# A change to a kernel

A Trainium2 kernel in Tile for eight cores. Each change is traced through the code before it is run; then its result is given, and at the end why.

## The inputs

From the reference program:

~~~python
D_MODEL = 2048
BATCH = 1
SEQ = 256
DEPTH = 1
GRID_W = 64
CTX_LEN = 256
EPS = 1e-6
N_BRANCH = 3
N_MOD = 6
N_HEADS = 16
N_KV_HEADS = 4
HEAD_DIM = 128
GROUP = N_HEADS // N_KV_HEADS
ROPE_PAIRS = HEAD_DIM // 4
ROPE_THETA = 10000.0
Q_BLOCK = 128
Q_WIDTH = N_HEADS * HEAD_DIM
KV_WIDTH = N_KV_HEADS * HEAD_DIM
LRU_WIDTH = D_MODEL
LRU_BLOCKS = 16
LRU_BLOCK = LRU_WIDTH // LRU_BLOCKS
LRU_CONV = 4
LRU_C = 8.0
SC_WIDTH = D_MODEL
SC_CONV = 3
PEER_HEADS = 8
PEER_NKEYS = 128
PEER_EXPERTS = PEER_NKEYS * PEER_NKEYS
PEER_QDIM = 256
PEER_TOPK = 16
PEER_BLOCK = 64
IN_SPLITS = (Q_WIDTH, KV_WIDTH, KV_WIDTH, LRU_WIDTH, LRU_WIDTH, SC_WIDTH, SC_WIDTH, SC_WIDTH, N_BRANCH * D_MODEL)
IN_WIDTH = Q_WIDTH + 2 * KV_WIDTH + 2 * LRU_WIDTH + 3 * SC_WIDTH + N_BRANCH * D_MODEL
kernel_name = 'hybrid_dit_gqa_rglru_shortconv_peer'
~~~

The reference program's inputs, by name, type and shape, before any split over the cores:

~~~text
x: bfloat16 [1, 256, 2048]
c: bfloat16 [1, 2048]
ctx: bfloat16 [1, 256, 2048]
c_ctx: bfloat16 [2048]
w_mod: bfloat16 [1, 2048, 12288]
b_mod: bfloat16 [1, 12288]
norm_mix: bfloat16 [1, 2048]
norm_ffn: bfloat16 [1, 2048]
w_in: bfloat16 [1, 2048, 19456]
q_norm: bfloat16 [1, 128]
k_norm: bfloat16 [1, 128]
lru_conv_w: bfloat16 [1, 4, 2048]
lru_conv_b: bfloat16 [1, 2048]
lru_wa: bfloat16 [1, 2, 16, 128, 128]
lru_ba: bfloat16 [1, 2, 2048]
lru_wx: bfloat16 [1, 2, 16, 128, 128]
lru_bx: bfloat16 [1, 2, 2048]
lru_lambda: bfloat16 [1, 2, 2048]
sc_conv_w: bfloat16 [1, 3, 2048]
sc_conv_b: bfloat16 [1, 2048]
w_o_attn: bfloat16 [1, 2048, 2048]
w_o_lru: bfloat16 [1, 2048, 2048]
w_o_sc: bfloat16 [1, 2048, 2048]
w_out: bfloat16 [1, 2048, 2048]
peer_wq: bfloat16 [1, 2048, 2048]
peer_k1: bfloat16 [1, 8, 128, 128]
peer_k2: bfloat16 [1, 8, 128, 128]
peer_u: bfloat16 [1, 16384, 2048]
peer_v: bfloat16 [1, 16384, 2048]
~~~

## The kernel

This version passes the check below. Parts that the changes do not touch are left out, as marked.

~~~python
import numpy as np
import concourse.bass as bass
from concourse import mybir
from concourse.kernels.custom_comms.mesh import (
    tile_mesh_allgather_device,
    tile_mesh_alltoall_device,
)
DT = mybir.dt
F32, F16, BF, U32 = DT.float32, DT.float16, DT.bfloat16, DT.uint32
ACT = mybir.ActivationFunctionType
ALU = mybir.AluOpType
AX = mybir.AxisListType
ALL = ("core_a", "core_b", "hbm")
GROUPS = [list(range(8))]
D = 2048
EPS = 1e-6
NEG = -3.0e38
def input_shard_spec():
    return {
# ... lines 20 to 28 left out
        "w_o_attn": (None, None, ALL),
        "w_o_lru": (None, None, ALL),
        "w_o_sc": (None, None, ALL),
# ... lines 32 to 39 left out
def rope_tables():
    inv = 10000.0 ** (-np.arange(32, dtype=np.float32) / 32)
    t = np.arange(256)
    ang = np.stack([(t // 64)[:, None] * inv, (t % 64)[:, None] * inv], 1).astype(np.float32)
    c, s = np.cos(ang), np.sin(ang)
    cc = np.stack([c, c], 2)
    ss = np.stack([-s, s], 2)
    tab = np.stack([cc, ss], 1).reshape(2, 128, 2, 128)
    return np.ascontiguousarray(tab.transpose(1, 2, 0, 3)).astype(np.float32)
def kernel(tc, ins, outs):
    nc = tc.nc
    ET = mybir.EngineType
    with (
# ... lines 53 to 65 stand in the diff
    ET = mybir.EngineType
    out = outs[0]
    pid = nc.sync.partition_id()
    V, S, P, T = nc.vector, nc.scalar, nc.gpsimd, nc.tensor
    c_rope = nc.inline_tensor(rope_tables(), name="c_rope")
    c_ident = nc.inline_tensor(np.eye(128, dtype=np.float32), name="c_ident")
    c_iota = nc.inline_tensor(np.tile(np.arange(128, dtype=np.float32), (128, 1)), name="c_iota")
    def ps(shape, dtype=F32, name="mm"):
        return pm.tile(shape, dtype, name=name, tag="mm")
    def pst(shape, dtype, name="tp"):
        return pt.tile(shape, dtype, name=name, tag="tp")
    def b8(shape, dtype=BF, name="b8"):
# ... lines 78 to 93 stand in the diff
                in_=view[256 * q : 256 * q + 256, :].rearrange("(k p) n -> p k n", p=128),
            )
        return t
    v128 = lambda ap: ap.rearrange("(k p) -> k p", p=128)
    ident = cst.tile([128, 128], F32, name="ident")
    S.dma_start(out=ident[:], in_=c_ident[:, :])
    rows1 = cst.tile([32, 128], BF, name="rows1")
    nc.sync.dma_start(out=rows1[0:16, :], in_=v128(ins["c"][0]))
    S.dma_start(out=rows1[16:32, :], in_=v128(ins["c_ctx"][:]))
    rows2 = cst.tile([28, 128], BF, name="rows2")
    nc.sync.dma_start(
        out=rows2[0:12, :],
        in_=ins["b_mod"][0].rearrange("(j r k p) -> r j k p", j=6, r=8, k=2)[bass.ds(pid, 1)].rearrange(
# ... lines 107 to 109 left out
    S.dma_start(out=rows2[12:28, :], in_=v128(ins["norm_mix"][0]))
    rows3 = cst.tile([7, 256], BF, name="rows3")
    P.dma_start(out=rows3[0:1, :], in_=ins["norm_ffn"][0:1, :])
    nc.sync.dma_start(
        out=rows3[1:7, :],
        in_=ins["b_mod"][0].rearrange("(j r c) -> r j c", j=6, r=8)[bass.ds(pid, 1)].rearrange("o j c -> (o j) c"),
    )
    rows = cst.tile([32, 128], BF, name="rows")
    smalls = {}
    r0 = 0
    def addrows(key, ap, n):
        nonlocal r0
        P.dma_start(out=rows[r0 : r0 + n, :], in_=ap)
        smalls[key] = r0
        r0 += n
    addrows("lam", ins["lru_lambda"][0].rearrange("w (k p) -> (w k) p", p=128), 4)
    addrows("ba", ins["lru_ba"][0].rearrange("w (k p) -> (w k) p", p=128), 4)
    addrows("bx", ins["lru_bx"][0].rearrange("w (k p) -> (w k) p", p=128), 4)
    addrows("cw", ins["lru_conv_w"][0].rearrange("w (k p) -> (w k) p", p=128), 8)
    addrows("cb", v128(ins["lru_conv_b"][0]), 2)
    addrows("sw", ins["sc_conv_w"][0].rearrange("w (k p) -> (w k) p", p=128), 6)
    addrows("sb", v128(ins["sc_conv_b"][0]), 2)
# ... lines 132 to 139 stand in the diff
        src = (ins["x"] if i < 2 else ins["ctx"])[0, (i % 2) * 128 : (i % 2) * 128 + 128, :]
        for q in range(2):
            nc.sync.dma_start(out=xr[:, q * 1024 : q * 1024 + 1024], in_=src[:, q * 1024 : q * 1024 + 1024])
        xrs.append(xr)
    win = ins["w_in"]
    def wcols(base, name):
        return wchunk(win[0, :, bass.ds(pid * 256 + base, 256)], name)
    kvoff = nc.sync.snap((pid // 2) * 128)
    load_x(0)
    load_x(1)
    load_mod(0)
    load_mod(1)
# ... lines 152 to 154 left out
    idb = cst.tile([128, 128], BF, name="idb")
# ... lines 156 to 162 left out
    colp = pst([128, 32], BF, "colp")
    T.transpose(colp[:], rows1[:], idb[0:32, 0:32])
# ... lines 165 to 168 left out
    V.scalar_tensor_tensor(sil[:], sil[:], 1.0, cc_[:], ALU.add, ALU.mult)
    s16 = cst.tile([128, 16, 2], F16, name="s16")
    V.tensor_scalar(s16[:], sil[:].rearrange("p (l k) -> p k l", l=2), 0.5, None, ALU.mult)
    colp2 = pst([128, 28], BF, "colp2")
    T.transpose(colp2[:], rows2[:], idb[0:28, 0:28])
# ... lines 174 to 185 left out
    def scale_x(i):
        V.tensor_scalar(rst[:, i : i + 1], ssq[:, i : i + 1], 1.0 / D, EPS, ALU.mult, ALU.add)
        P.tensor_tensor(rst[:, i : i + 1], rst[:, i : i + 1], mhalf[:, 0:1], ALU.pow)
        V.tensor_scalar(xns[i][:], xrs[i][:], rst[:, i : i + 1], None, ALU.mult)
    def transpose_x(i):
        for h in range(2):
            tp = pst([128, 8, 128], F16)
            for k in range(8):
                kt = h * 8 + k
                T.transpose(tp[:, k, :], xns[i][:, kt * 128 : kt * 128 + 128], id16[:])
# ... lines 196 to 198 left out
            else:
                S.activation(dst, tp[:], ACT.Copy)
    def modulate(l):
        for k in range(16):
# ... lines 203 to 206 left out
            elif k % 8 == 5 or (k % 4 == 1 and l == 1):
                P.tensor_scalar(h, h, a, b, ALU.mult, ALU.add)
            else:
                V.tensor_scalar(h, h, a, b, ALU.mult, ALU.add)
# ... lines 211 to 216 left out
    mp = ps([128, 2, 2, 2], F32, "mp01")
    def mod_first(j):
        for k in range(16):
            for i in range(2):
                T.matmul(
                    mp[:, j, i, :], wmod[j][:, k, i * 128 : i * 128 + 128], s16[:, k, :],
                    start=(j + k + i == 0), stop=(j + k + i == 17), skip_group_check=True,
# ... lines 224 to 229 left out
    for j in range(2):
        V.tensor_tensor(
            mine[:, :, j, :], mp[:, j, :, :], bm[:, j, :].unsqueeze(2).to_broadcast([128, 2, 2]), ALU.add
        )
    mall = cst.tile([128, 8, 2, 2, 2], F32, name="mall")
    tile_mesh_allgather_device(
# ... lines 236 to 238 left out
        "R p c -> S p R c",
        replica_groups=GROUPS,
    )
    colp3 = pst([128, 32], BF, "colp3")
    T.transpose(colp3[:, 0:r0], rows[0:r0, :], idb[0:r0, 0:r0])
    cols = cst.tile([128, 32], F32, name="cols")
    V.tensor_copy(cols[:, 0:r0], colp3[:, 0:r0])
    own = cst.tile([128, 2, 7], F32, name="own")
    colp4 = pst([128, 2, 8], BF, "colp4")
    for i in range(2):
        T.transpose(colp4[:, i, 0:7], rows3[:, i::2], idb[0:7, 0:7])
    V.tensor_copy(own[:], colp4[:, :, 0:7])
# ... lines 251 to 260 left out
    V.scalar_tensor_tensor(
# ... lines 262 to 264 left out
        nmc.unsqueeze(2).to_broadcast([128, 16, 2]),
        ALU.add,
# ... lines 267 to 273 left out
    V.scalar_tensor_tensor(sp[:, 0], sp[:, 0], 0.0, sp[:, 1], ALU.max, ALU.add)
    V.tensor_scalar(sp[:, 2], sp[:, 0], 4.0, None, ALU.mult)
    V.tensor_scalar(sp[:, 3], sp[:, 0], -4.0, None, ALU.mult)
    wkv = w8([128, 16, 256], BF, "wkv")
    for q in range(8):
        for j in range(2):
            nc.sync.dma_start(
                out=wkv[:, 2 * q : 2 * q + 2, j * 128 : j * 128 + 128],
                in_=win[0, 256 * q : 256 * q + 256, bass.ds(kvoff + (2048 + 512 * j), 128)].rearrange(
# ... lines 283 to 285 left out
    gains = cst.tile([128, 2, 128], BF, name="gains")
    nc.sync.dma_start(out=gains[:, 0, :], in_=ins["q_norm"][0:1, :].to_broadcast([128, 128]))
    nc.sync.dma_start(out=gains[:, 1, :], in_=ins["k_norm"][0:1, :].to_broadcast([128, 128]))
# ... lines 289 to 291 left out
    lw = cst.tile([128, 2, 2, 2, 128], BF, name="lw")
    for g, key in enumerate(("lru_wa", "lru_wx")):
        for d in range(2):
            nc.sync.dma_start(out=lw[:, g, d], in_=ins[key][0, d].rearrange("b c d -> c b d"))
    uTs = [None] * 8
    uns = [None] * 16
    def load_u(e):
        un = n4(BF, "un")
        uns[e] = un
        for q in range(4):
            nc.sync.dma_start(
                out=un[32 * q : 32 * q + 32, :].rearrange("p (e c) -> p e c", e=4),
                in_=ins["peer_u"][0, e * 128 : e * 128 + 128, q * 512 : q * 512 + 512].rearrange(
                    "(e p) c -> p e c", p=32
                ),
# ... lines 307 to 313 stand in the diff
            V.transpose(dst[:, :, 32 * eb : 32 * eb + 32], src[:, eb])
    W = {}
    def load_w(name, base):
# ... lines 317 to 324 stand in the diff
        for k in range(16):
            T.matmul(
                qkv[t][:, 0:256], hT[:, k, t * 128 : t * 128 + 128], wq_[:, k, :],
                start=(k == 0), stop=(k == 15),
            )
    transpose_x(2)
    transpose_x(3)
    modulate(1)
    junk = tmp.tile([128, 128], F32, name="junk")
    vt = cst.tile([128, 4, 128], F16, name="vt")
    qk16 = natp.tile([128, 4, 3, 128], F16, name="qk16", tag="n4")
    def kv_proj(t):
        for k in range(16):
            T.matmul(
# ... lines 339 to 341 left out
    def qk_stat(t):
        for h in (0, 1, 2) if t < 2 else (2,):
            S.activation(junk[:], qkv[t][:, h * 128 : h * 128 + 128], ACT.Square, accum_out=qss[:, t, h : h + 1])
        S.activation(vt[:, t, :], qkv[t][:, 384:512], ACT.Copy)
        V.tensor_scalar(qss[:, t], qss[:, t], 1.0 / 128, EPS, ALU.mult, ALU.add)
        P.tensor_tensor(qss[:, t], qss[:, t], mhalf[:, 0:3], ALU.pow)
    def qk_norm(t):
        if t < 2:
            qn = tmp.tile([128, 3, 128], F32, name="qn")
            ra = tmp.tile([128, 3, 128], F32, name="ra")
            for h in range(3):
                V.scalar_tensor_tensor(
                    qn[:, h], qkv[t][:, h * 128 : h * 128 + 128], qss[:, t, h : h + 1],
                    gains[:, 1 if h == 2 else 0, :], ALU.mult, ALU.mult,
                )
            qv = qn[:].rearrange("p h (a f x) -> p (h a) f x", a=2, f=2)
            rv = ra[:].rearrange("p h (a f x) -> p (h a) f x", a=2, f=2)
            sv = rope[:, 1, t].rearrange("p (a f x) -> p a f x", a=2, f=2)
            for h in range(3):
                for f in range(2):
                    V.tensor_tensor(
                        rv[:, 2 * h : 2 * h + 2, f, :], qv[:, 2 * h : 2 * h + 2, 1 - f, :], sv[:, :, f, :], ALU.mult
                    )
            V.tensor_tensor(qn[:], qn[:], rope[:, 0, t].unsqueeze(1).to_broadcast([128, 3, 128]), ALU.mult)
            V.tensor_tensor(qk16[:, t], qn[:], ra[:], ALU.add)
        else:
            V.scalar_tensor_tensor(
                qk16[:, t, 2], qkv[t][:, 256:384], qss[:, t, 2:3], gains[:, 1, :], ALU.mult, ALU.mult
            )
# ... lines 371 to 389 stand in the diff
        for l in range(2):
            for k in range(16):
                T.matmul(
                    a[:, l * 256 : l * 256 + 256], wl[:, k, i * 128 : i * 128 + 128], hTs[l][:, k, :],
# ... lines 394 to 401 stand in the diff
        uc = tmp.tile([128, 2, 256], F32, name="uc")
        V.tensor_scalar(uc[:], lp[:, :, 0:256], col("cw", i), col("cb", i), ALU.mult, ALU.add)
# ... lines 404 to 412 stand in the diff
        za = ps([128, 512], F32, "za")
# ... lines 414 to 428 stand in the diff
        qp = pst([128, 2, 256], F16, "qp")
        for h in range(2):
            for t in range(2):
                T.transpose(qp[:, h, t * 128 : t * 128 + 128], qk16[:, t, h, :], id16[:])
        V.tensor_copy(qT[:], qp[:])
        kp = pst([128, 512], F16, "kp")
        for t in range(4):
            T.transpose(kp[:, t * 128 : t * 128 + 128], qk16[:, t, 2, :], id16[:])
        S.activation(kTa[:], kp[:], ACT.Copy)
# ... lines 438 to 442 left out
    def scores(h, t):
        q = h * 2 + t
        s = ps([128, 512], F32, "s")
        T.matmul(s[:], qT[:, h, t * 128 : t * 128 + 128], kTa[:], start=True, stop=True)
        V.tensor_reduce(mx[:, q, 0:1], s[:], AX.X, ALU.max)
        V.tensor_scalar(mx[:, q, 1:2], mx[:, q, 0:1], -sc_, None, ALU.mult)
        p16 = p16s[q] = tmp.tile([128, 512], F16, name="p16")
# ... lines 450 to 453 left out
    def p_transpose(h, t):
        if t == 0:
            pTs[h] = tmp.tile([128, 4, 256], F16, name="pT")
        pp = pst([128, 4, 128], F16, "pp")
        for k in range(4):
            T.transpose(pp[:, k, :], p16s[h * 2 + t][:, k * 128 : k * 128 + 128], id16[:])
        V.tensor_copy(pTs[h][:, :, t * 128 : t * 128 + 128], pp[:])
    def attend(h):
        o = ps([128, 256], F32, "o")
        for k in range(4):
            T.matmul(o[:], vt[:, k, :], pTs[h][:, k, :], start=(k == 0), stop=(k == 3))
        S.activation(attT[:, h, :], o[:], ACT.Copy, scale=2.0 ** -7)
    def gather(dst, src, stream):
        tile_mesh_allgather_device(
            tc, dst[:].rearrange("p (r c) t -> p r c t", r=8), src[:], "R p c t -> S p R c t",
            replica_groups=GROUPS, stream=stream,
        )
    def proj_mm(w, name):
        a = ps([128, 2, 256], F32, name)
        for i in range(2):
            for k in range(16):
                T.matmul(a[:, i, :], w[:, k, i * 128 : i * 128 + 128], hT[:, k, :], start=(k == 0), stop=(k == 15))
# ... lines 476 to 530 stand in the diff
            S.activation(tt4[:, j], tt4[:, j], ACT.Sqrt, scale=0.25)
    hh = {}
    def recur(d, i):
        j = 2 * d + i
        V.tensor_tensor(tt4[:, j], tt4[:, j], ti4[:, j], ALU.mult)
        h_ = hh[d, i] = tmp.tile([128, 512], F32, name="hh")
        a, t = aa4[:, j], tt4[:, j]
        if d == 0:
            V.tensor_tensor_scan(h_[:, 256:512], a[:, 256:512], t[:, 256:512], 0.0, ALU.mult, ALU.add)
            V.tensor_tensor_scan(h_[:, 0:256], a[:, 0:256], t[:, 0:256], h_[:, 511:512], ALU.mult, ALU.add)
        else:
            V.tensor_tensor_scan(h_[:, ::-1], a[:, ::-1], t[:, ::-1], 0.0, ALU.mult, ALU.add)
# ... lines 543 to 551 stand in the diff
    for i in range(2):
        recur(0, i)
        recur(1, i)
        V.tensor_tensor(hl[:, i], hh[0, i][:, 0:256], hh[1, i][:, 0:256], ALU.add)
    V.scalar_tensor_tensor(lruT[:], hl[:], 2.0 ** -7, gg[:], ALU.mult, ALU.mult)
    lruA = b8([128, 16, 256], F16, "lruA")
    gather(lruA, lruT, "lru")
    iota = cst.tile([128, 128], F32, name="iota")
    nc.sync.dma_start(out=iota[:], in_=c_iota[:, :])
    kk = cst.tile([128, 2, 128], BF, name="kk")
    nc.sync.dma_start(out=kk[:, 0, :], in_=ins["peer_k1"][0, 0])
# ... lines 563 to 568 stand in the diff
        t = tmp.tile([128, 2, 256], F32, name="gt")
        S.activation(t[:], a[:], ACT.Tanh, scale=0.5)
        gt.append(t)
    mo = cst.tile([128, 4, 2], F32, name="mo")
    def mod_late(j):
        mp2 = pst([128, 2], F32, "mp2")
        for i in range(2):
            for k in range(16):
                T.matmul(
                    mp2[:, i : i + 1], wmod[j][:, k, i::2], s16[:, k, 0:1],
# ... lines 579 to 619 stand in the diff
    def gather_half(dst, src, t, stream):
        tile_mesh_allgather_device(
            tc, dst[:, t].rearrange("p (r c) t -> p r c t", c=2), src[:],
# ... lines 623 to 630 stand in the diff
                    T.matmul(
                        a[:, i, :], w[:, k, i * 128 : i * 128 + 128], src[:, k, tok[t]],
# ... lines 633 to 642 stand in the diff
        for t in range(2):
            T.transpose(xtp[:, i, t * 128 : t * 128 + 128], xown[:, t, i::2], idb[:])
    V.tensor_copy(xTo[:], xtp[:])
    kT = cst.tile([128, 2, 128], BF, name="kT")
    ktp = pst([128, 2, 128], BF, "ktp")
    for w in range(2):
        T.transpose(ktp[:, w, :], kk[:, w, :], idb[:])
    V.tensor_copy(kT[:], ktp[:])
    sh16 = cst.tile([128, 16], F16, name="sh16")
    V.tensor_copy(sh16[:], sha[:])
    qbp = pst([128, 2], F32, "qbp")
    for i in range(2):
        for k in range(16):
            T.matmul(
                qbp[:, i : i + 1], wpq[:, k, i * 128 : i * 128 + 128], sh16[:, k : k + 1],
                start=(k == 0), stop=(k == 15),
# ... lines 659 to 672 stand in the diff
    hown = [cst.tile([128, 2, 128], F16, name=f"hown{t}") for t in range(2)]
    hsh = [cst.tile([128, 2, 128], F16, name=f"hsh{t}") for t in range(2)]
    sqm = cst.tile([128, 2], F32, name="sqm")
    sqa = cst.tile([128, 2, 8], F32, name="sqa")
    r2 = cst.tile([128, 2], F32, name="r2")
    rbs = cst.tile([128, 2, 128], F32, name="rbs")
    q16 = cst.tile([128, 2, 256], F16, name="q16")
    rbp = {}
    def z_half(t):
        z = ps([128, 2, 128], F32, "z")
        for i in range(2):
            for k in range(16):
                T.matmul(z[:, i, :], wo[:, k, i::2], YA[:, t, k, :], start=(k == 0), stop=(k == 15))
        for i in range(2):
            V.scalar_tensor_tensor(x2[:, i, tok[t]], z[:, i, :], m2c[:, i : i + 1], xTo[:, i, tok[t]], ALU.mult, ALU.add)
        for i in range(2):
            V.tensor_scalar(hown[t][:, i], x2[:, i, tok[t]], a2c[:, i : i + 1], None, ALU.mult)
        gather_half(hA, hown[t], t, f"h{t}")
        sq = tmp.tile([128, 2, 128], F32, name="sq")
        S.activation(sq[:], x2[:, :, tok[t]], ACT.Square)
        sqp = pst([128, 1], F32, "sqp")
        for i in range(2):
            T.matmul(sqp[:], sq[:, i, :], ones[:], start=(i == 0), stop=(i == 1))
        V.tensor_copy(sqm[:, t : t + 1], sqp[:])
        tile_mesh_allgather_device(
            tc, sqa[:, t, :].unsqueeze(2), sqm[:, t : t + 1], "R p c -> S p R c",
            replica_groups=GROUPS, stream=("att", "sc")[t],
        )
    def rstd_half(t):
        V.tensor_reduce(r2[:, t : t + 1], sqa[:, t, :], AX.X, ALU.add)
        V.tensor_scalar(r2[:, t : t + 1], r2[:, t : t + 1], 2.0 ** -10 / D, EPS * 2.0 ** -10, ALU.mult, ALU.add)
        P.tensor_tensor(r2[:, t : t + 1], r2[:, t : t + 1], mhalf[:, 0:1], ALU.pow)
        r2b = tmp.tile([128, 128], F32, name="r2b")
        V.tensor_copy(r2b[:], r2[:, t : t + 1].to_broadcast([128, 128]))
        rb = pst([128, 128], F32, "rb")
        T.matmul(rb[:], r2b[:], ident[:], start=True, stop=True)
        hf = tmp.tile([128, 2, 128], F32, name="hf")
        for i in range(2):
            V.scalar_tensor_tensor(hf[:, i], x2[:, i, tok[t]], a2c[:, i : i + 1], rb[:], ALU.mult, ALU.mult)
            V.tensor_scalar(hsh[t][:, i], hf[:, i], mo[:, 1, i : i + 1], None, ALU.add)
        S.activation(rbs[:, t], rb[:], ACT.Copy)
        tile_mesh_allgather_device(
            tc, hP[:, t].rearrange("p (s c) t -> p s c t", s=8), hsh[t][:],
# ... lines 716 to 722 stand in the diff
            for k in range(16):
                T.matmul(
                    pq[:, i, :], wpq[:, k, i * 128 : i * 128 + 128], hA[:, t, k, :],
                    start=(k == 0), stop=(k == 15),
                )
        return pq
    def q_half(t, pq):
        qf = tmp.tile([128, 2, 128], F32, name="qf")
        V.tensor_tensor(qf[:], pq[:], rbs[:, t].unsqueeze(1).to_broadcast([128, 2, 128]), ALU.mult)
        for i in range(2):
            S.activation(q16[:, i, tok[t]], qf[:, i], ACT.Identity, bias=qb[:, i : i + 1])
        sp_ = ps([128, 2, 128], F32, "sp_")
        for w in range(2):
            T.matmul(sp_[:, w, :], q16[:, w, tok[t]], kT[:, w, :], start=True, stop=True)
# ... lines 737 to 750 stand in the diff
    pos = cst.tile([128, 2, 16], U32, name="pos")
    gs = cst.tile([128, 2, 4], F32, name="gs")
    ge = cst.tile([128, 2, 3, 16], F32, name="ge")
    rt = cst.tile([128, 2, 3, 16], F16, name="rt")
    io3 = b8([128, 128, 8], F16, "io3")
    def top16(vals, idx, src, scratch):
        V.max(vals[:, 0:8], src)
        V.max_index(idx[:, 0:8], vals[:, 0:8], src)
        V.match_replace(scratch, vals[:, 0:8], src, NEG)
        V.max(vals[:, 8:16], scratch)
        V.max_index(idx[:, 8:16], vals[:, 8:16], scratch)
    def route(t):
        ss = sss[t]
        s2 = tmp.tile([128, 256], F32, name="s2")
        for w in range(2):
            top16(v16[:, t, w], ix[:, t, w], ss[:, w, :], s2[:, 0:128])
        cand = tmp.tile([128, 16, 16], F32, name="cand")
        V.tensor_tensor(
            cand[:],
            v16[:, t, 0, :].unsqueeze(2).to_broadcast([128, 16, 16]),
            v16[:, t, 1, :].unsqueeze(1).to_broadcast([128, 16, 16]),
            ALU.add,
# ... lines 773 to 775 left out
    def gate_tanh(t):
        S.activation(ge[:, t, 0], vc[:, t], ACT.Tanh, bias=gs[:, t, 0:1], scale=0.5)
    def gate_norm(t):
        V.tensor_scalar(ge[:, t, 1], ge[:, t, 0], -1.0, 1.0, ALU.mult, ALU.add)
        V.reciprocal(ge[:, t, 1], ge[:, t, 1])
        V.scalar_tensor_tensor(ge[:, t, 2], ge[:, t, 0], 1.0, ge[:, t, 1], ALU.add, ALU.mult)
        V.tensor_reduce(gs[:, t, 1:2], ge[:, t, 2], AX.X, ALU.add)
        V.reciprocal(gs[:, t, 2:3], gs[:, t, 1:2])
        V.tensor_scalar(rt[:, t, 2, :], ge[:, t, 2], gs[:, t, 2:3], None, ALU.mult)
# ... lines 785 to 807 stand in the diff
        i = e % 2
        a = ps([128, 2, 128], F32, "act")
        for k in range(16):
            T.matmul(
# ... lines 812 to 820 stand in the diff
                nc.sync.dma_start(
                    out=v[:, i, q * 1024 : q * 1024 + 1024],
# ... lines 823 to 847 stand in the diff
            T.transpose(rtp[:, y, t * 128 : t * 128 + 128], rt[:, t, y, :], id16[:])
    rts = cst.tile([16, 3, 256], F16, name="rts")
    V.tensor_copy(rts[:], rtp[:])
    RT = cst.tile([128, 3, 32], F16, name="RT")
# ... lines 852 to 866 stand in the diff
    Ws = b8([128, 128, 32], F16, "Ws")
    ohs = []
    def one_hots(h):
# ... lines 870 to 876 stand in the diff
    def w_build(t4):
        wp = ps([128, 4, 128], F32, "wp")
        o0, o1 = ohs[t4 // 2]
        for q in range(4):
            t = (t4 % 2) * 4 + q
            T.matmul(wp[:, q, :], o1[:, :, t], o0[:, :, t], start=True, stop=True)
        S.activation(Ws[:, :, t4 * 4 : t4 * 4 + 4].rearrange("p i t -> p t i"), wp[:], ACT.Copy)
    one_hots(0)
    one_hots(1)
    trans_u(12)
    trans_u(13)
    u_mm(11)
    u_mm(12)
# ... lines 890 to 893 left out
    trans_u(14)
    trans_u(15)
    u_mm(13)
# ... lines 897 to 899 left out
    tile_mesh_alltoall_device(
# ... lines 901 to 903 left out
        replica_groups=GROUPS, stream="sc",
    )
    u_mm(14)
    u_mm(15)
    for e in range(16):
        V.tensor_tensor(
            AT[:, e, :].rearrange("p (r t) -> p r t", r=8),
            AT[:, e, :].rearrange("p (r t) -> p r t", r=8),
            Wr[:, :, e, :],
            ALU.mult,
        )
    def finish(t0, n, ob):
        op = pst([128, 256], BF, "op")
        for i in range(2):
            T.transpose(op[0:n, i * 128 : i * 128 + 128], ob[:, i, :], idb[:])
        fin = tmp.tile([128, 256], BF, name="fin")
        V.tensor_copy(
            fin[0:n].rearrange("t (p i) -> t i p", i=2), op[0:n].rearrange("t (i p) -> t i p", i=2)
# ... lines 922 to 928 stand in the diff
        ro = tmp.tile([128, 2, n], F32, name="ro")
        V.tensor_reduce(ro[:].rearrange("p i t -> p (i t)"), por[:].rearrange("p r c -> p c r"), AX.X, ALU.add)
        ob = tmp.tile([128, 2, n], BF, name="ob")
        for i in range(2):
            V.scalar_tensor_tensor(
                ob[:, i], ro[:, i], mo[:, 3, i : i + 1], x2[:, i, t0 : t0 + n], ALU.mult, ALU.add
# ... lines 935 to 952 stand in the diff
                S.activation(pob[:, 2 * s2_ : 2 * s2_ + 2], a[:], ACT.Copy)
            if s2_ == 1 and pend is not None:
                ob = reduce_out(*pend)
            if s2_ == 2 and pend is not None:
                finish(pend[0], pend[1], ob)
        por = b8([128, 8, 2 * n], BF, "por")
        tile_mesh_alltoall_device(tc, por[:], pob[:].rearrange("p s i t -> p s (i t)"), replica_groups=GROUPS)
        pend = (t0, n, por)
    ob = reduce_out(*pend)
    finish(pend[0], pend[1], ob)
~~~

## The check

Each version is built for the chip and then run in the instruction-level simulator with its race detector on. The run must end, and the outputs must be finite and agree with the reference within bounds. A version can fail by a data race, a semaphore race, a deadlock, NaN or inf, wrong values, a read of memory that it has not written, or a refusal by the build. The simulator fills memory that was never written with NaN and refuses most reads of bytes that still belong to an earlier tile. Tile gives a tile its slot at its first write; tiles of one tag take their slots in the order in which the code first writes them, while other ready work may be reordered; a deadlock over slots is found when the kernel is built.

## Change 1, to the kernel above

~~~diff
--- before.py
+++ after.py
@@ -53,13 +53,13 @@
         tc.sbuf_pool(name="cst", bufs=1) as cst,
         tc.sbuf_pool(name="wp", bufs=5) as wpool,
         tc.sbuf_pool(name="ap", bufs=5) as apool,
-        tc.sbuf_pool(name="uv", bufs=7) as uvpool,
+        tc.sbuf_pool(name="uv", bufs=1) as uvpool,
         tc.sbuf_pool(name="nat", bufs=4) as natp,
         tc.sbuf_pool(name="tmp", bufs=10) as tmpp,
         tc.psum_pool(name="pm", bufs=6) as pm,
         tc.psum_pool(name="pt", bufs=2) as pt,
     ):
-        with tc.manual_schedule(engines={ET.PE, ET.SP, ET.Activation, ET.DVE}):
+        with tc.manual_schedule(engines={ET.PE, ET.SP, ET.Activation, ET.DVE, ET.Pool}):
             body(tc, ins, outs, cst, wpool, apool, uvpool, natp, tmpp, pm, pt)
 def body(tc, ins, outs, cst, wpool, apool, uvpool, natp, tmpp, pm, pt):
     nc = tc.nc
@@ -78,16 +78,16 @@
         return apool.tile(shape, dtype, name=name, tag="b8")
     def w8(shape, dtype=BF, name="w8"):
         return wpool.tile(shape, dtype, name=name, tag="w8")
-    def uv8(shape, dtype=BF, name="uv8"):
-        return uvpool.tile(shape, dtype, name=name, tag="uv8")
+    def uv8(slot, shape, dtype=BF, name="uv8"):
+        return uvpool.tile(shape, dtype, name=name, tag=f"uv{slot}")
     def n4(dtype, name="n4"):
         return natp.tile([128, D], dtype, name=name, tag="n4")
     class tmp:
         @staticmethod
         def tile(shape, dtype, name="t2", **_):
             return tmpp.tile(shape, dtype, name=name, tag="t2")
-    def wchunk(view, name):
-        t = w8([128, 16, 256], BF, name)
+    def wchunk(view, name, slot=None):
+        t = w8([128, 16, 256], BF, name) if slot is None else uv8(slot, [128, 16, 256], BF, name)
         for q in range(8):
             nc.sync.dma_start(
                 out=t[:, 2 * q : 2 * q + 2, :],
@@ -132,8 +132,8 @@
     def col(key, k=0):
         return cols[:, smalls[key] + k : smalls[key] + k + 1]
     wmod = {}
-    def load_mod(j):
-        wmod[j] = wchunk(ins["w_mod"][0, :, bass.ds(pid * 256 + j * 2048, 256)], f"wm{j}")
+    def load_mod(j, slot=None):
+        wmod[j] = wchunk(ins["w_mod"][0, :, bass.ds(pid * 256 + j * 2048, 256)], f"wm{j}", slot)
     xrs = []
     def load_x(i):
         xr = n4(BF, f"x{i}")
@@ -307,7 +307,7 @@
             )
     def trans_u(e):
         if e % 2 == 0:
-            uTs[e // 2] = uv8([128, 8, 256], F32, "uT")
+            uTs[e // 2] = uv8((5, 6, 0, 1, 2, 4, 3, 5)[e // 2], [128, 8, 256], F32, "uT")
         dst = uTs[e // 2][:, :, (e % 2) * 128 : (e % 2) * 128 + 128]
         src = uns[e][:].bitcast(F32).rearrange("p (e h s j) -> p e s h j", e=4, h=2, s=8)
         for eb in range(4):
@@ -317,8 +317,8 @@
         W[name] = wcols(base, "w" + name)
     load_u(0)
     load_w("cg", 9216)
+    load_w("ux", 11264)
     load_u(1)
-    load_w("ux", 11264)
     load_w("bg", 7168)
     qkv = [ps([128, 512], F32, "qkv") for _ in range(4)]
     for t in range(2):
@@ -371,19 +371,19 @@
     kv_proj(0)
     qk_stat(0)
     kv_proj(1)
+    qk_stat(1)
     trans_u(0)
     qk_norm(0)
-    qk_stat(1)
     kv_proj(2)
     kv_proj(3)
-    trans_u(1)
-    qk_norm(1)
     qk_stat(2)
     qk_stat(3)
+    qk_norm(1)
+    load_mod(2, 3)
+    load_w("lg", 5120)
     load_u(2)
-    load_w("lg", 5120)
-    load_u(3)
     load_w("g0", 13312)
+    load_mod(3, 4)
     u16 = tmp.tile([128, 2, 2, 256], F16, name="u16")
     def l_proj(i):
         a = ps([128, 512], F32, "lps")
@@ -394,8 +394,8 @@
                     start=(k == 0), stop=(k == 15),
                 )
         lp = tmp.tile([128, 2, 259], F32, name="lp")
-        V.memset(lp[:, :, 0:2], 0.0)
-        V.memset(lp[:, :, 258:259], 0.0)
+        P.memset(lp[:, :, 0:2], 0.0)
+        P.memset(lp[:, :, 258:259], 0.0)
         S.activation(lp[:, :, 2:258], a[:].rearrange("p (s t) -> p s t", s=2), ACT.Copy)
         return lp
     def l_conv(i, lp):
@@ -404,9 +404,10 @@
         for w in (1, 2, 3):
             dst = u16[:, i] if w == 3 else uc[:]
             V.scalar_tensor_tensor(dst, lp[:, :, w : w + 256], col("cw", 2 * w + i), uc[:], ALU.mult, ALU.add)
-    aa4 = uv8([128, 4, 512], F32, "aa4")
-    tt4 = uv8([128, 4, 512], F32, "tt4")
-    ti4 = uv8([128, 4, 512], F32, "ti4")
+    aa4 = uv8(0, [128, 4, 512], F32, "aa4")
+    tt4 = uv8(1, [128, 4, 512], F32, "tt4")
+    ti4 = uv8(2, [128, 4, 512], F32, "ti4")
+    lth = {}
     def lru_gates(d, i):
         j = d * 2 + i
         uf = u16[:, i].rearrange("p s t -> p (s t)")
@@ -414,15 +415,19 @@
         T.matmul(za[:], lw[:, 0, d, i, :], uf, start=True, stop=True)
         zx = ps([128, 512], F32, "zx")
         T.matmul(zx[:], lw[:, 1, d, i, :], uf, start=True, stop=True)
-        th = tmp.tile([128, 512], F32, name="th")
+        th = lth[j] = tmp.tile([128, 512], F32, name="th")
         aa, tt, ti = aa4[:, j], tt4[:, j], ti4[:, j]
         S.activation(th[:], za[:], ACT.Tanh, bias=hba[:, j : j + 1], scale=0.5)
         S.activation(ti, zx[:], ACT.Tanh, bias=hba[:, 4 + j : 5 + j], scale=0.5)
         S.activation(aa, th[:], ACT.Exp, bias=sp[:, 3, j : j + 1], scale=sp[:, 3, j : j + 1])
         S.activation(tt, th[:], ACT.Tanh, bias=sp[:, 2, j : j + 1], scale=sp[:, 2, j : j + 1])
         S.activation(th[:], aa, ACT.Square)
+    def lru_drive(d, i):
+        j = d * 2 + i
+        uf = u16[:, i].rearrange("p s t -> p (s t)")
+        tt, ti = tt4[:, j], ti4[:, j]
         V.scalar_tensor_tensor(ti, ti, 1.0, uf, ALU.add, ALU.mult)
-        V.scalar_tensor_tensor(tt, th[:], 1.0, tt, ALU.add, ALU.mult)
+        V.scalar_tensor_tensor(tt, lth[j][:], 1.0, tt, ALU.add, ALU.mult)
     qT = cst.tile([128, 2, 256], F16, name="qT")
     kTa = cst.tile([128, 512], F16, name="kTa")
     def qk_transpose():
@@ -476,55 +481,57 @@
         return a
     def short_conv():
         cup = tmp.tile([128, 2, 258], F32, name="cup")
-        V.memset(cup[:, :, 0:1], 0.0)
-        V.memset(cup[:, :, 257:258], 0.0)
+        P.memset(cup[:, :, 0:1], 0.0)
+        P.memset(cup[:, :, 257:258], 0.0)
         V.tensor_tensor(cup[:, :, 1:257], ux[:], cgs[:], ALU.mult)
         cv = tmp.tile([128, 2, 256], F32, name="cv")
         for i in range(2):
-            V.tensor_scalar(cv[:, i], cup[:, i, 0:256], col("sw", i), col("sb", i), ALU.mult, ALU.add)
+            P.tensor_scalar(cv[:, i], cup[:, i, 0:256], col("sw", i), col("sb", i), ALU.mult, ALU.add)
             for w in (1, 2):
                 V.scalar_tensor_tensor(
                     cv[:, i], cup[:, i, w : w + 256], col("sw", 2 * w + i), cv[:, i], ALU.mult, ALU.add
                 )
         return cv
     lp0 = l_proj(0)
+    l_conv(0, lp0)
     qk_norm(2)
     qk_norm(3)
-    l_conv(0, lp0)
     lp1 = l_proj(1)
     lru_gates(0, 0)
+    l_conv(1, lp1)
+    cg = proj_mm(W["cg"], "cg")
+    trans_u(1)
     qk_transpose()
+    cgs = tmp.tile([128, 2, 256], F32, name="cgs")
+    S.activation(cgs[:], cg[:], ACT.Copy)
+    lru_drive(0, 0)
+    lru_gates(1, 0)
     scores(0, 0)
     scores(0, 1)
-    l_conv(1, lp1)
-    lru_gates(1, 0)
+    lru_drive(1, 0)
+    lru_gates(0, 1)
+    ux = proj_mm(W["ux"], "ux")
     p_norm(0)
     p_norm(1)
-    cg = proj_mm(W["cg"], "cg")
-    cgs = tmp.tile([128, 2, 256], F32, name="cgs")
-    S.activation(cgs[:], cg[:], ACT.Copy)
     scores(1, 0)
     scores(1, 1)
-    lru_gates(0, 1)
+    load_w("g1", 15360)
+    load_w("g2", 17408)
+    lru_drive(0, 1)
+    lru_gates(1, 1)
+    p_transpose(0, 0)
+    p_transpose(0, 1)
+    cv = short_conv()
+    bg = proj_mm(W["bg"], "bg")
     p_norm(2)
     p_norm(3)
-    trans_u(2)
-    ux = proj_mm(W["ux"], "ux")
-    p_transpose(0, 0)
-    p_transpose(0, 1)
-    lru_gates(1, 1)
-    cv = short_conv()
-    bg = proj_mm(W["bg"], "bg")
+    lru_drive(1, 1)
     p_transpose(1, 0)
     p_transpose(1, 1)
-    trans_u(3)
     scT = cst.tile([128, 2, 256], F16, name="scT")
     V.scalar_tensor_tensor(scT[:], cv[:], 2.0 ** -7, bg[:], ALU.mult, ALU.mult)
     scA = b8([128, 16, 256], F16, "scA")
     gather(scA, scT, "sc")
-    load_w("g1", 15360)
-    load_mod(2)
-    load_w("g2", 17408)
     for i in range(2):
         for d in range(2):
             j = 2 * d + i
@@ -543,9 +550,11 @@
     lruT = cst.tile([128, 2, 256], F16, name="lruT")
     gg = tmp.tile([128, 2, 256], F32, name="gg")
     hl = tmp.tile([128, 2, 256], F32, name="hl")
-    lg = proj_mm(W["lg"], "lg")
     attend(0)
     attend(1)
+    w_at = wchunk(ins["w_o_attn"][0], "w_o_attn")
+    w_sc = wchunk(ins["w_o_sc"][0], "w_o_sc")
+    lg = proj_mm(W["lg"], "lg")
     attA = b8([128, 16, 256], F16, "attA")
     gather(attA, attT, "att")
     S.activation(gg[:], lg[:], ACT.Gelu_apprx_tanh)
@@ -563,6 +572,7 @@
     nc.sync.dma_start(out=kk[:, 1, :], in_=ins["peer_k2"][0, 0])
     iob = cst.tile([128, 128], F16, name="iob")
     V.tensor_copy(iob[:], iota[:])
+    trans_u(2)
     gt = []
     def gate(n):
         a = proj_mm(W[n], n)
@@ -579,41 +589,35 @@
                     start=(k == 0), stop=(k == 15),
                 )
         V.tensor_tensor(mo[:, j - 2], mp2[:], own[:, :, j + 1], ALU.add)
-    load_mod(3)
+    load_u(3)
+    w_lr = wchunk(ins["w_o_lru"][0], "w_o_lru")
     gate("g0")
-    load_mod(4)
+    mod_late(2)
     gate("g1")
-    w_sc = wchunk(ins["w_o_sc"][0], "w_o_sc")
-    mod_late(2)
-    gate("g2")
-    w_at = wchunk(ins["w_o_attn"][0], "w_o_attn")
     mod_late(3)
     sha = cst.tile([128, 16], F32, name="sha")
     tile_mesh_allgather_device(
         tc, sha[:].rearrange("p (r c) -> p r c", r=8), mo[:, 1], "R p c -> S p R c",
         replica_groups=GROUPS, stream="att",
     )
-    w_lr = wchunk(ins["w_o_lru"][0], "w_o_lru")
-    mod_late(4)
-    a2c = cst.tile([128, 2], F32, name="a2c")
-    V.tensor_scalar(a2c[:], mo[:, 2], 1.0, 2.0 ** -5, ALU.add, ALU.mult)
-    V.tensor_tensor(a2c[:], a2c[:], own[:, :, 0], ALU.mult)
-    m2c = cst.tile([128, 2], F32, name="m2c")
-    V.tensor_scalar(m2c[:], mo[:, 0], 64.0, None, ALU.mult)
-    xown = cst.tile([128, 2, 256], BF, name="xown")
-    nc.sync.dma_start(
-        out=xown[:], in_=ins["x"][0, :, bass.ds(pid * 256, 256)].rearrange("(t p) c -> p t c", p=128)
-    )
+    gate("g2")
+    trans_u(3)
     wo = wchunk(ins["w_out"][0], "w_out")
+    load_mod(4, 3)
     wpq = w8([128, 16, 256], BF, "wpq")
     for q in range(8):
         nc.sync.dma_start(
             out=wpq[:, 2 * q : 2 * q + 2, :].rearrange("p i n -> p (i n)"),
             in_=ins["peer_wq"][0, 256 * q : 256 * q + 256, :].rearrange("(p i) n -> p (i n)", i=2),
         )
-    load_mod(5)
+    xown = cst.tile([128, 2, 256], BF, name="xown")
+    nc.sync.dma_start(
+        out=xown[:], in_=ins["x"][0, :, bass.ds(pid * 256, 256)].rearrange("(t p) c -> p t c", p=128)
+    )
     load_u(4)
     load_u(5)
+    a2c = cst.tile([128, 2], F32, name="a2c")
+    m2c = cst.tile([128, 2], F32, name="m2c")
     tok = [slice(0, 128), slice(128, 256)]
     YT = [cst.tile([128, 2, 128], F16, name=f"YT{t}") for t in range(2)]
     YA = b8([128, 2, 16, 128], F16, "YA")
@@ -623,8 +627,7 @@
             "R p c t -> S p R c t", replica_groups=GROUPS, stream=stream,
         )
     for t in range(2):
-        pos_ = []
-        for w, src, g in ((w_sc, scA, 2), (w_at, attA, 0), (w_lr, lruA, 1)):
+        for w, src, g in ((w_at, attA, 0), (w_sc, scA, 2), (w_lr, lruA, 1)):
             a = ps([128, 2, 128], F32, "po")
             for i in range(2):
                 for k in range(16):
@@ -633,10 +636,15 @@
                         start=(k == 0), stop=(k == 15),
                     )
             V.scalar_tensor_tensor(gt[g][:, :, tok[t]], gt[g][:, :, tok[t]], 1.0, a[:], ALU.add, ALU.mult)
-            if g == 0:
+            if g == 2:
                 V.tensor_tensor(gt[0][:, :, tok[t]], gt[0][:, :, tok[t]], gt[2][:, :, tok[t]], ALU.add)
         V.tensor_tensor(YT[t][:], gt[0][:, :, tok[t]], gt[1][:, :, tok[t]], ALU.add)
         gather_half(YA, YT[t], t, f"h{t}")
+        if t == 0:
+            mod_late(4)
+            V.tensor_scalar(a2c[:], mo[:, 2], 1.0, 2.0 ** -5, ALU.add, ALU.mult)
+            V.tensor_tensor(a2c[:], a2c[:], own[:, :, 0], ALU.mult)
+            V.tensor_scalar(m2c[:], mo[:, 0], 64.0, None, ALU.mult)
     xTo = cst.tile([128, 2, 256], F32, name="xTo")
     xtp = pst([128, 2, 256], BF, "xtp")
     for i in range(2):
@@ -659,14 +667,12 @@
             )
     qb = cst.tile([128, 2], F32, name="qb")
     V.tensor_copy(qb[:], qbp[:])
-    mod_late(5)
     trans_u(4)
-    trans_u(5)
-    fence = cst.tile([1, 16], F16, name="fence")
-    nc.sync.dma_start(out=fence[0:1, 0:8], in_=YA[0:1, 1, 15, 0:8])
     load_u(6)
     load_u(7)
-    load_u(8)
+    fence = cst.tile([1, 32], F16, name="fence")
+    def hold(ap, i):
+        nc.sync.dma_start(out=fence[0:1, 8 * i : 8 * i + 8], in_=ap)
     x2 = cst.tile([128, 2, 256], F32, name="x2")
     hA = b8([128, 2, 16, 128], F16, "hA")
     hP = b8([128, 2, 16, 128], F16, "hP")
@@ -716,7 +722,12 @@
             "R (s j) c t -> S (R j) s c t", {"j": 16}, replica_groups=GROUPS, stream=f"h{t}",
         )
     z_half(0)
+    trans_u(5)
+    hold(hA[0:1, 0, 15, 0:8], 0)
+    load_mod(5)
+    load_u(8)
     z_half(1)
+    trans_u(6)
     def pq_half(t):
         pq = ps([128, 2, 128], F32, "pq")
         for i in range(2):
@@ -737,14 +748,17 @@
         ss = tmp.tile([128, 2, 128], F32, name="ss")
         S.activation(ss[:], sp_[:], ACT.Copy)
         return ss
+    mod_late(5)
+    hold(hA[0:1, 1, 15, 0:8], 1)
+    load_u(9)
     pqs = [pq_half(0)]
     rstd_half(0)
     pqs.append(pq_half(1))
+    sss = [q_half(0, pqs[0])]
+    trans_u(7)
     rstd_half(1)
-    sss = [q_half(t, pqs[t]) for t in range(2)]
-    trans_u(6)
-    trans_u(7)
-    nc.sync.dma_start(out=fence[0:1, 8:16], in_=hP[0:1, 1, 15, 0:8])
+    sss.append(q_half(1, pqs[1]))
+    hold(hP[0:1, 1, 15, 0:8], 2)
     v16 = cst.tile([128, 2, 2, 16], F32, name="v16")
     ix = cst.tile([128, 2, 2, 16], U32, name="ix")
     vc = cst.tile([128, 2, 16], F32, name="vc")
@@ -785,23 +799,25 @@
     pab = cst.tile([128, 2, 2, 16], U32, name="pab")
     paf = cst.tile([128, 4, 16], F32, name="paf")
     ixf = cst.tile([128, 4, 16], F32, name="ixf")
-    def decode(t):
+    eqs = {}
+    def decode(t, E):
         V.tensor_scalar(pab[:, t, 0, :], pos[:, t], 4, None, ALU.arith_shift_right)
         V.tensor_scalar(pab[:, t, 1, :], pos[:, t], 15, None, ALU.bitwise_and)
         V.tensor_copy(paf[:, 2 * t : 2 * t + 2], pab[:, t])
         V.tensor_copy(ixf[:, 2 * t : 2 * t + 2], ix[:, t])
-        eq = tmp.tile([128, 2, 16, 16], F32, name="eq")
-        V.tensor_tensor(
+        eq = eqs[t] = tmp.tile([128, 2, 16, 16], F32, name="eq")
+        E.tensor_tensor(
             eq[:],
             paf[:, 2 * t : 2 * t + 2].unsqueeze(3).to_broadcast([128, 2, 16, 16]),
             iota[:, 0:16].unsqueeze(1).unsqueeze(1).to_broadcast([128, 2, 16, 16]),
             ALU.is_equal,
         )
-        V.tensor_tensor(
+        E.tensor_tensor(
             eq[:], eq[:], ixf[:, 2 * t : 2 * t + 2].unsqueeze(2).to_broadcast([128, 2, 16, 16]), ALU.mult
         )
+    def decode_sum(t):
         with nc.allow_low_precision("indices up to 127 are exact in float16"):
-            V.tensor_reduce(rt[:, t, 0:2, :], eq[:], AX.X, ALU.add)
+            V.tensor_reduce(rt[:, t, 0:2, :], eqs[t][:], AX.X, ALU.add)
     AT = b8([128, 16, 256], BF, "AT")
     def u_mm(e):
         u = uTs[e // 2][:].bitcast(BF).rearrange("p j (e b) -> p j e b", b=2)
@@ -812,9 +828,18 @@
                 a[:], u[:, k // 2, i * 128 : i * 128 + 128, k % 2], hP[:, :, k, :], start=(k == 0), stop=(k == 15),
             )
         S.activation(AT[:, e, :], a[:].rearrange("p h t -> p (h t)"), ACT.Gelu_apprx_tanh)
+    def u_half(e, t):
+        u = uTs[e // 2][:].bitcast(BF).rearrange("p j (e b) -> p j e b", b=2)
+        i = e % 2
+        a = ps([128, 128], F32, "acth")
+        for k in range(16):
+            T.matmul(
+                a[:], u[:, k // 2, i * 128 : i * 128 + 128, k % 2], hP[:, t, k, :], start=(k == 0), stop=(k == 15),
+            )
+        S.activation(AT[:, e, tok[t]], a[:], ACT.Gelu_apprx_tanh)
     vts = []
     def load_v(e2):
-        v = (w8 if e2 < 5 else uv8)([128, 2, D], BF, "v")
+        v = w8([128, 2, D], BF, "v") if e2 < 5 else uv8((6, 0, 1)[e2 - 5], [128, 2, D], BF, "v")
         for i in range(2):
             e = e2 * 2 + i
             for q in range(2):
@@ -823,25 +848,34 @@
                     in_=ins["peer_v"][0, e * 128 : e * 128 + 128, q * 1024 : q * 1024 + 1024],
                 )
         vts.append(v)
-    load_u(9)
+    load_v(0)
+    load_u(10)
+    load_v(1)
+    load_u(11)
+    load_v(2)
+    for e in range(3):
+        u_half(e, 0)
+    for e in range(3):
+        u_half(e, 1)
     route(0)
-    u_mm(0)
-    u_mm(1)
-    u_mm(2)
+    decode(0, P)
     gate_tanh(0)
+    trans_u(8)
     route(1)
     gate_norm(0)
+    decode_sum(0)
     u_mm(3)
     u_mm(4)
+    gate_tanh(1)
+    decode(1, V)
+    gate_norm(1)
+    decode_sum(1)
+    for e in range(12, 16):
+        load_u(e)
+        load_v(e // 2 - 3) if e % 2 == 0 else None
     u_mm(5)
-    gate_tanh(1)
-    decode(0)
-    gate_norm(1)
-    decode(1)
-    for e in range(10, 16):
-        load_u(e)
-        load_v((e - 10) // 2) if e % 2 == 0 else None
     u_mm(6)
+    u_mm(7)
     rtp = pst([16, 3, 256], F16, "rtp")
     for t in range(2):
         for y in range(3):
@@ -852,15 +886,12 @@
     tile_mesh_alltoall_device(
         tc, RT[:], rts[:], "R k y (S t) -> S (R k) y t", replica_groups=GROUPS, stream="att"
     )
-    for e in range(8, 12):
+    V.tensor_copy(io3[:], iota[:].unsqueeze(2).to_broadcast([128, 128, 8]))
+    for e in range(9, 12):
         trans_u(e)
-    V.tensor_copy(io3[:], iota[:].unsqueeze(2).to_broadcast([128, 128, 8]))
-    u_mm(7)
     u_mm(8)
     u_mm(9)
     u_mm(10)
-    load_v(3)
-    load_v(4)
     load_v(5)
     load_v(6)
     load_v(7)
@@ -870,7 +901,7 @@
         o0 = tmp.tile([128, 128, 8], F16, name="o0")
         o1 = tmp.tile([128, 128, 8], F16, name="o1")
         bc = lambda y: RT[:, y, 8 * h : 8 * h + 8].unsqueeze(1).to_broadcast([128, 128, 8])
-        V.tensor_tensor(o1[:], io3[:], bc(1), ALU.is_equal)
+        (V if h < 2 else P).tensor_tensor(o1[:], io3[:], bc(1), ALU.is_equal)
         V.tensor_tensor(o0[:], io3[:], bc(0), ALU.is_equal)
         V.tensor_tensor(o0[:], o0[:], bc(2), ALU.mult)
         ohs.append((o0, o1))
@@ -922,7 +953,7 @@
         )
         fa = b8([128, 8, 256], BF, "fa")
         tile_mesh_allgather_device(
-            tc, fa[0:n], fin[0:n], "R p c -> S p R c", replica_groups=GROUPS, stream=f"h{t0 // 16 % 2}"
+            tc, fa[0:n], fin[0:n], "R p c -> S p R c", replica_groups=GROUPS, stream="h0" if t0 == 112 else "h1"
         )
         nc.sync.dma_start(out=out[0, t0 : t0 + n, :].rearrange("p (r c) -> p r c", r=8), in_=fa[0:n])
     def reduce_out(t0, n, por):
@@ -935,18 +966,21 @@
             )
         return ob
     pend = None
-    for t0, n in ((0, 112), (112, 80), (192, 64)):
+    for t0, n in ((0, 112), (112, 96), (208, 48)):
         pob = b8([128, 8, 2, n], BF, "pob")
         for s2_ in range(4):
             a = ps([128, 2, 2, n], F32, "vo")
-            for si in range(2):
-                for i in range(2):
-                    d = 256 * (2 * s2_ + si) + i
-                    for e in range(16):
-                        T.matmul(
-                            a[:, si, i, :], vts[e // 2][:, e % 2, d : d + 255 : 2],
-                            AT[:, e, t0 : t0 + n], start=(e == 0), stop=(e == 15),
-                        )
+            four = [(si, i) for si in range(2) for i in range(2)]
+            if t0 == 0 and s2_ == 0:
+                order = [(si, i, e) for e in range(16) for si, i in four]
+            else:
+                order = [(si, i, e) for si, i in four for e in range(16)]
+            for m, (si, i, e) in enumerate(order):
+                d = 256 * (2 * s2_ + si) + i
+                T.matmul(
+                    a[:, si, i, :], vts[e // 2][:, e % 2, d : d + 255 : 2], AT[:, e, t0 : t0 + n],
+                    start=(m == 0), stop=(m == 63), skip_group_check=True,
+                )
             if s2_ % 2 == 0:
                 V.tensor_copy(pob[:, 2 * s2_ : 2 * s2_ + 2], a[:])
             else:
~~~

### Trace

1. The diff in order.
- `uv` becomes seven one-buffer tags `uv0`..`uv6`; Pool joins the manual engines; `uv8`, `wchunk` and `load_mod` take a slot.
- `trans_u` uses slots (5,6,0,1,2,4,3,5).
- Loads are reordered: `wm2` in uv3, `wm3` in uv4, later `wm4` in uv3.
- `lru_gates` splits; `lru_drive` reads `lth[j]`.
- Memsets, one `tensor_scalar`, `decode(0)` and two one-hots go to Pool.
- `w_at`, `w_sc` and `w_lr` load earlier; `mod_late(4)` runs inside the `t` loop.
- `fence` grows to [1,32] and is written by `hold`.
- `u_half` covers experts 0 to 2; `load_v` is remapped.
- Output chunks become 112, 96, 48; "vo" gets one start per bank; the `finish` streams change.

2. Each uv tag in code order.
- uv0: `aa4`, uT2 (`trans_u(4)`), v6.
- uv1: `tt4`, uT3, v7.
- uv2: `ti4`, uT4.
- uv3: wm2, wm4, uT6.
- uv4: wm3, uT5.
- uv5: uT0, uT7.
- uv6: uT1, v5.
Does any new tenant precede its predecessor's last reader?
- `trans_u(4)`, `(6)` and `(8)` follow `recur`.
- `load_mod(4, 3)` follows `mod_late(2)`.
- `trans_u(10)` follows `mod_late(3)`; `trans_u(12)` follows `mod_late(4)`.
- `trans_u(14)` follows `u_half(0..1, *)`.
- `load_v(5)`, `(6)`, `(7)` follow the last users of uT1 (`u_mm(3)`), uT2 (`u_mm(5)`) and uT3 (`u_mm(7)`).
Every tenant is 8 KiB a partition: 4·512·4, 8·256·4, 16·256·2 and 2·2048·2 are each 8192. The seven together match the old seven buffers.

3. Tag `w8` has five buffers. Does the SP order make a cycle? The visible order is wm0, wm1, the q weights (line left out), wkv, wl (line left out), cg, ux, bg, lg, g0, g1, g2, w_at, w_sc, w_lr, wo, wpq, wm5, v0..v4.
- g1 waits for cg, g2 for ux, w_at for bg. Each projection stands earlier on PE or needs only loads issued before.
- `w_sc` waits for lg, and `lg = proj_mm(W["lg"], "lg")` follows it in the text. That matmul is on PE and needs lg, which SP loaded long before; PE does not wait for SP to pass `w_sc`.
- `w_lr` waits for `gate("g0")`, with g0 already loaded: the same answer.
- wo and wpq wait for g1 and g2, whose gates precede.
- wm5 waits for w_at's t=1 use, which precedes.
- v0..v4 wait for w_sc, w_lr, wo, wpq and wm5; `mod_late(5)` precedes `load_v(4)`.
No cycle.

4. Tag `n4` has four buffers: x0..x3 and their `xns` tiles (line left out), then u0, u1, qk16, u2, u3, and so on. u3 needs `trans_u(0)`, u4 `trans_u(1)`, u5 the end of qk16 in `qk_transpose`, u6 `trans_u(2)`, u8 `trans_u(4)`, u11 `trans_u(7)`, u12 `trans_u(8)`. All precede their load in the text. u13 needs `trans_u(9)`, which comes later, so SP waits there. Could DVE wait for SP meanwhile? Up to `trans_u(9)` DVE does the routing rest, `rts` and `io3`; u9 is already loaded by `load_u(9)`. uT5 for `trans_u(10)` and `(11)` sits in uv4, free since `mod_late(3)`. It proceeds, so u13, u14 and u15 get their buffers.

5. Tag `t2` has ten buffers, and `th` now lives until its drive. The worst window, after `lru_gates(1, 1)`: u16, cgs, four p16, the last th, pT0, cup, cv make ten. The th tiles of j=0, 2, 1 were freed by `lru_drive(0,0)`, `(1,0)`, `(0,1)`. pT1 is the eleventh, but the two p16 of head 0 are read by `p_transpose(0, *)`, earlier in the text. It fits without a cycle. `eqs[0]` lives across `route(1)` beside a few short-lived tiles: far below ten.

6. LRU data. `lru_gates` leaves th = aa² in `th`, and `lru_drive` computes (1+ti)·uf and (th+1)·tt. All four pairs are gated: (0,0), (1,0), (0,1), (1,1); each drive follows its gate and precedes the `ACT.Sqrt` loop. `l_conv(1)` writes `u16[:, 1]` before `lru_gates(0, 1)`. Names and values agree.

7. Pool operands. `lp`, `cup`, `cv`, `eq`, `paf`, `iota`, `io3`, `RT` are SBUF tiles, so the Trainium skill's rule that GpSimd cannot access PSUM is kept. `cup[:, i, 0:256]` includes column 0, set by `P.memset`, and columns written by DVE; both are tracked dependencies. The Trainium skill's GPSIMD page warns that successive Pool instructions do not order different cores. Do the two operations on `eq` cross partitions? They stay in the same partitions, hence on the same cores, and Tile adds semaphores besides. Broadcast operands have three free dimensions, within a 4-D pattern. The skill does not list `is_equal` for Pool; it calls ordinary elementwise work slow there, not absent. A small doubt stays.

8. Pool in program order: does it block? Its arithmetic waits only for work earlier in the text. The SP stalls of steps 3 and 4 wait for PE and DVE work that needs no Pool instruction later in the text. No ring forms in the printed lines; the internals of the mesh helpers are not shown.

9. Late modulation. `mod_late(4)` writes `mo[:, 2]` before `a2c` is formed at t=0, and `z_half` comes after the loop. `m2c` reads `mo[:, 0]` from `mod_late(2)`. `mo[:, 1]` precedes the `sha` gather. `mo[:, 3]` comes from `mod_late(5)`, long before `reduce_out`. `gt[2]` is added to `gt[0]` at g == 2, after both products now that w_at runs first.

10. `hold` writes fence elements 0:8, 8:16, 16:24 of 32. Index 15 of `hA` and `hP` lies inside 16, and each gather is issued earlier in the text.

11. AT coverage: `u_half` writes experts 0..2 in both token halves; `u_mm` runs 3..10 and 11..15. uTs[1] for e=2 is written by `trans_u(2)`. Chunks 112+96+48 sum to 256. `load_v(e // 2 - 3)` gives 3 and 4 at e=12 and e=14, so `vts` runs 0..7.

12. "vo" accumulation. At n=112 the tile is 2·2·112·4 = 1792 bytes, one bank. m=0 starts with an output of 128 partitions. The Trainium skill's PSUM page says such a matmul clears the bits of the whole bank over the quadrants written. The first matmul of each of the other three regions therefore finds clear bits and overwrites; later ones add. At m=1 region (0,1), e=0 overwrites; m=4 is (0,0), e=1 and adds; m=63 is the last. In the other order, m=16 begins a region with clear bits. No second start breaks a group, unlike one start per region in interleaved order.

13. Streams: chunks at 0 and 208 use "h1", 112 uses "h0"; alternation is kept. The earlier "h1" use, the `hP` gather, is consumed by `u_half` and `u_mm` first. The helper's semaphore code is not shown.

14. Weighing. No certain fault is found. The riskiest new access is the interleaved "vo" accumulation, closed by `start=(m == 0)` over a one-bank tile. Next is the `w_sc` load ahead of lg's reader, closed by PE needing nothing later from SP. Remaining doubt lies in Pool's manual order with the unseen helpers. The forecast is a pass.

Verdict before the run: it passes the check (chance of passing: 84 in 100).

### Result

The version was refused by the build.

~~~text
AssertionError: tensor_tensor on nc.gpsimd: is_equal with in0 dt.float32, in1 dt.float32 and out dt.float32 has no Pool-engine datapath: with a floating-point out the Pool engine runs only pow, or add, subtract and mult on floating-point inputs (neuron-cc: NCC_IBIR766 "the Pool engine only supports pow/add/subtract/mult for float TensorTensor", or NCC_IXCG966 / NCC_IXCG083 when in0 is a 32- or 64-bit integer); use nc.vector.tensor_tensor
~~~

## Trying a fix

The build refuses `tensor_tensor` on `nc.gpsimd` with `is_equal` and float32 for both inputs and the output. With a floating-point output the message allows Pool only pow, add, subtract and mult. The call `decode(0, P)` makes `E` the Pool engine, and `E.tensor_tensor` then compares `paf` with `iota` into `eq`, all F32. Step 7 left a small doubt about this operator. The same slip stands in `one_hots`, where `(V if h < 2 else P)` compares into the F16 tile `o1`. This repair puts both comparisons on the Vector engine. The multiply into `eq` is legal and stays on `E`. In `one_hots` the floating-point multiply by `bc(2)` can take the comparison's place on Pool for `h >= 2`, which keeps the intended sharing.

~~~diff
--- before.py
+++ after.py
@@ -807,5 +807,5 @@
         V.tensor_copy(ixf[:, 2 * t : 2 * t + 2], ix[:, t])
         eq = eqs[t] = tmp.tile([128, 2, 16, 16], F32, name="eq")
-        E.tensor_tensor(
+        V.tensor_tensor(
             eq[:],
             paf[:, 2 * t : 2 * t + 2].unsqueeze(3).to_broadcast([128, 2, 16, 16]),
@@ -902,7 +902,7 @@
         o1 = tmp.tile([128, 128, 8], F16, name="o1")
         bc = lambda y: RT[:, y, 8 * h : 8 * h + 8].unsqueeze(1).to_broadcast([128, 128, 8])
-        (V if h < 2 else P).tensor_tensor(o1[:], io3[:], bc(1), ALU.is_equal)
+        V.tensor_tensor(o1[:], io3[:], bc(1), ALU.is_equal)
         V.tensor_tensor(o0[:], io3[:], bc(0), ALU.is_equal)
-        V.tensor_tensor(o0[:], o0[:], bc(2), ALU.mult)
+        (V if h < 2 else P).tensor_tensor(o0[:], o0[:], bc(2), ALU.mult)
         ohs.append((o0, o1))
     def w_build(t4):
~~~

Every printed comparison now runs on the Vector engine, and in `decode` and `one_hots` Pool keeps only float multiplies that the message permits. Tile orders each Pool multiply after the Vector comparison and before its reader. Tile sizes, tags and first-write order stay the same, so no space is added. Pool waits only on earlier work. The remaining risk is a second fault that the early refusal hid, in Pool's manual order or the slot changes; a pass is likelier. Chance of passing: 82 in 100.

The patched version passed the check.

The run confirms that the patched version builds and passes; it was not run on a chip. It cures the fault. The first comparison into `eq` and, for `h >= 2`, the one into `o1` lose their place on Pool, while a multiply of `o0` gains one. No run tested either hunk alone. The printed calls are `one_hots(0)` and `one_hots(1)`, so any call with `h >= 2` stands in left-out lines.

## Why change 1 failed

The rule comes from the builder's message: what decides is the ALU operation together with its dtypes, not the memory, the partitions or the shape. Before the change both comparisons ran on `V`, and every printed `P.tensor_tensor` used `ALU.pow`, which Pool may run. The F16 comparison falls under the same rule, but the run stopped at the F32 one, so its refusal was not shown.

On a chip. The build refuses this version, so no program exists and nothing reaches a chip.

The trace in hindsight. Step 7 went wrong. It met the right lines and dismissed the question with "it calls ordinary elementwise work slow there, not absent. A small doubt stays." A general remark on elementwise work does not show that Pool runs this operation with these dtypes, and step 14 then ranked the "vo" accumulation above it. The step checked memory, partitions and dimensions, but not the operation with its dtypes. A float comparison was new among the printed `P.tensor_tensor` lines; that marks the risk, while the refusal itself needs the builder's rule.

Step 7 also listed `eq`, `paf`, `iota`, `io3` and `RT` without separating the F32 call from the F16 one.

To carry over. When an elementwise instruction moves to Pool, check its ALU operation together with its dtypes against what Pool runs: for a `tensor_tensor` with floating-point output, only `pow`, or add, subtract and mult on floating-point inputs, so `is_equal` stays on the Vector engine.
